# A change to a kernel

A Trainium2 kernel in Tile. Each change is traced through the code before it is run; then its result is given, and at the end why.

## The inputs

From the reference program:

~~~python
D_MODEL = 1024
BATCH = 1
SEQ = 256
DEPTH = 2
HEAD_DIM = 64
NSA_HEADS = 8
NSA_KV_HEADS = 2
NSA_GROUP = NSA_HEADS // NSA_KV_HEADS
RET_HEADS = 8
CMP_BLOCK = 32
CMP_STRIDE = 16
CMP_HIDDEN = 256
SEL_BLOCK = 64
N_SELECT = 16
N_LOCAL_SEL = 2
WINDOW = 512
Q_BLOCK = 128
RET_CHUNK = 128
D_FF = 3584
N_EXPERTS = 8
TOP_K = 2
PLE_DIM = 256
EPS = 1e-6
NEG_INF = -1e30
BIG = 1e9
N_DENSE = (DEPTH + 1) // 2
N_MOE = DEPTH // 2
NSA_Q_COLS = NSA_HEADS * HEAD_DIM
NSA_KV_COLS = NSA_KV_HEADS * HEAD_DIM
NSA_GATE_COLS = 3 * NSA_HEADS
RET_COLS = RET_HEADS * HEAD_DIM
SPLIT_SIZES = (NSA_Q_COLS,) + (NSA_KV_COLS,) * 6 + (NSA_GATE_COLS,) + (RET_COLS,) * 4
IN_COLS = NSA_Q_COLS + 6 * NSA_KV_COLS + NSA_GATE_COLS + 4 * RET_COLS
MIX_WIDTH = NSA_Q_COLS + RET_COLS
kernel_name = "hybrid_nsa_retention_moe_ple"
_drawn_inputs = setup_inputs
def setup_inputs(seed: int = 0) -> dict:
    key = jax.random.key(seed)
    k = jax.random.split(key, 21)
    nrm = lambda kk, shape, scale: jax.random.normal(kk, shape, jnp.float32) * scale
    gain = lambda kk, shape: 1.0 + 0.01 * jax.random.normal(kk, shape, jnp.float32)
    return {
        "x": nrm(k[0], (BATCH, SEQ, D_MODEL), 1.0),
        "p": nrm(k[1], (DEPTH, BATCH, SEQ, PLE_DIM), 1.0),
        "w_in": nrm(k[2], (DEPTH, D_MODEL, IN_COLS), D_MODEL ** -0.5),
        "w_out": nrm(k[3], (DEPTH, MIX_WIDTH, D_MODEL), MIX_WIDTH ** -0.5),
        "g_mix": gain(k[4], (DEPTH, D_MODEL)),
        "g_ffn": gain(k[5], (DEPTH, D_MODEL)),
        "g_ple": gain(k[6], (DEPTH, D_MODEL)),
        "g_final": gain(k[7], (D_MODEL,)),
        "cmp_pos": nrm(k[8], (DEPTH, 2, CMP_BLOCK, HEAD_DIM), 0.1),
        "cmp_w1": nrm(k[9], (DEPTH, 2, CMP_BLOCK, HEAD_DIM, CMP_HIDDEN), (CMP_BLOCK * HEAD_DIM) ** -0.5),
        "cmp_w2": nrm(k[10], (DEPTH, 2, CMP_HIDDEN, HEAD_DIM), CMP_HIDDEN ** -0.5),
        "ret_gn": gain(k[11], (DEPTH, RET_COLS)),
        "ffn_gate": nrm(k[12], (N_DENSE, D_MODEL, D_FF), D_MODEL ** -0.5),
        "ffn_up": nrm(k[13], (N_DENSE, D_MODEL, D_FF), D_MODEL ** -0.5),
        "ffn_down": nrm(k[14], (N_DENSE, D_FF, D_MODEL), D_FF ** -0.5),
        "moe_router": nrm(k[15], (N_MOE, D_MODEL, N_EXPERTS), D_MODEL ** -0.5),
        "moe_gate": nrm(k[16], (N_MOE, N_EXPERTS, D_MODEL, D_FF), D_MODEL ** -0.5),
        "moe_up": nrm(k[17], (N_MOE, N_EXPERTS, D_MODEL, D_FF), D_MODEL ** -0.5),
        "moe_down": nrm(k[18], (N_MOE, N_EXPERTS, D_FF, D_MODEL), D_FF ** -0.5),
        "ple_proj": nrm(k[19], (DEPTH, PLE_DIM, D_MODEL), PLE_DIM ** -0.5),
        "ple_gate": nrm(k[20], (DEPTH, D_MODEL, D_MODEL), D_MODEL ** -0.5),
    }
def setup_inputs(seed=0):
    import zlib
    import numpy as np
    out = dict(_drawn_inputs(seed))
    spreads = {}
    factors = {'g_ple': 200.0, 'g_final': 188.901, 'ret_gn': 10.033, 'g_ffn': 5.103, 'cmp_pos': 3.239}
    for name, (base, spread) in spreads.items():
        noise = np.random.default_rng([zlib.crc32(name.encode()), seed]).standard_normal(out[name].shape)
        drawn = base * np.exp(spread * noise) if base else spread * noise
        out[name] = __import__('jax').numpy.asarray(drawn.astype(out[name].dtype))
    for name, factor in factors.items():
        out[name] = (out[name] * factor).astype(out[name].dtype)
    return out
~~~

## The kernel

This version passes the check below. Parts that the changes do not touch are left out, as marked.

~~~python
from contextlib import ExitStack
import numpy as np
import concourse.bass as bass
import concourse.tile as tile
from concourse import mybir
from concourse._compat import with_exitstack
F32 = mybir.dt.float32
F32R = mybir.dt.float32r
I32 = mybir.dt.int32
AF = mybir.ActivationFunctionType
ALU = mybir.AluOpType
AX = mybir.AxisListType
S, D, FF, NE, PLE = 256, 1024, 3584, 8, 256
DEPTH = 2
KC = D // 128
NT = S // 128
FCH = FF // 512
CAP = 128
# ... lines 19 to 23 left out
def shape_constants():
    c = {}
    c["ident"] = np.eye(128, dtype=np.float32)
    p = np.arange(128)[:, None]
    k = np.arange(256)[None, :]
    dist = (128 + p - k).astype(np.float64)
    c["dist"] = np.where(dist >= 0, dist, BIG).astype(np.float32)
# ... lines 31 to 36 left out
    c["qscale"] = qs.reshape(128, 4)
    c["slopes"] = sl.reshape(128, 16)
# ... lines 39 to 49 left out
    c["cdist"] = np.where(ok, dc, BIG).astype(np.float32).reshape(128, 32)
    c["cmask"] = ok.astype(np.float32).reshape(128, 32)
    comb = np.zeros((4, 2, 16, 2, 16), np.float32)
    for g in range(2):
        for i in range(15):
            comb[:, g, i, g, i] = 1.0
    comb[:, 0, 15, :, :15] = 1.0
    c["comb"] = comb.reshape(128, 32)
    vm = np.zeros((4, 2, 16, 4, 2), np.float32)
    for a in range(4):
        for g in range(2):
            vm[a, g, :, a, g] = 1.0
    c["vmask"] = vm.reshape(128, 8)
    c["tri"] = (np.arange(128)[:, None] < np.arange(128)[None, :]).astype(np.float32)
# ... lines 64 to 70 stand in the diff
    for n in names:
        at[n] = (o, o + small[n].shape[1])
        o = at[n][1]
    return c, at
@with_exitstack
def trunk(ctx: ExitStack, tc: tile.TileContext, a, cst, at, out, stop=None):
    nc = tc.nc
    ctx.enter_context(nc.allow_non_contiguous_dma(reason="strided parameter loads")) if hasattr(
        nc, "allow_non_contiguous_dma") else None
    base = ctx.enter_context(tc.tile_pool(name="base", bufs=1))
    rawp = ctx.enter_context(tc.tile_pool(name="rawp", bufs=RAWS))
    hip = ctx.enter_context(tc.tile_pool(name="hip", bufs=PARTS))
    lop = ctx.enter_context(tc.tile_pool(name="lop", bufs=PARTS))
    nrm = ctx.enter_context(tc.tile_pool(name="nrm", bufs=1))
    small = ctx.enter_context(tc.tile_pool(name="small", bufs=2))
    psw = ctx.enter_context(tc.tile_pool(name="psw", bufs=4, space=bass.MemoryType.PSUM))
    psa = ctx.enter_context(tc.tile_pool(name="psa", bufs=4, space=bass.MemoryType.PSUM))
    def bank(n=512):
        w = psw.tile([128, 512], F32, name="w")
        return w
    def acc():
        w = psa.tile([128, 512], F32, name="acc")
        return w
# ... lines 94 to 99 stand in the diff
    one = small.tile([128, 128], F32, name="diag")
    nc.vector.memset(one, 1.0)
    nc.vector.tensor_copy(tri[:, 1], one)
    ones = tri[:, 1].bitcast(F32)
    rt = base.tile([128, KC, NE], F32, name="rt")
    def residual_in(N):
        nc.sync.dma_start(h[:, 0], a["x"][0, 0:128, :])
        nc.scalar.dma_start(ident, cst["pack"][:, 0:128])
        N.gains()
        for n in range(2):
            N.half(0, n)
    def rest_in(N):
        nc.sync.dma_start(h[:, 1], a["x"][0, 128:256, :])
        for n in range(2):
            N.half(1, n)
        nc.sync.dma_start(pack[:, 128:], cst["pack"][:, 128:])
        rows = nrm.tile([128, 128], F32, name="junk")
        nc.vector.memset(rows, 0.0)
        nc.scalar.dma_start(rows[0:8], a["ret_gn"].rearrange("i (c p) -> (i c) p", p=128))
        nc.scalar.dma_start(rows[8:72], a["cmp_pos"].rearrange("i k (j a) d -> (i k j) (a d)", a=2))
        return rows
    def transpose_rows(rows):
        pg = bank()
        nc.tensor.transpose(pg[:, 0:128], rows, ident)
        nc.scalar.copy(gT, pg[:, 0:128])
        nc.scalar.copy(tri[:, 0], K["tri"])
    marks = {}
    def load(src, shape):
        n = shape[0] * shape[1]
        raw = rawp.tile([128, 2048], F32, name="raw")
        v = raw[:, :n].rearrange("p (a b) -> p a b", b=shape[1])
        nc.sync.dma_start(v, src)
        return raw, v
    def order(i, before):
        if before is not None:
            tc.add_manual_dep(i.ins, before.ins.name,
# ... lines 136 to 157 stand in the diff
        order(nc.tensor.matmul(o, l[0], r[0], start=start, stop=False, skip_group_check=skip), behind)
        nc.tensor.matmul(o, l[0], r[1], start=False, stop=False, skip_group_check=skip)
        nc.tensor.matmul(o, l[1], r[0], start=False, stop=stop, skip_group_check=skip)
    def pair(x, *ix):
        return x[0].__getitem__(ix), x[1].__getitem__(ix)
    def rsqrt(v, n):
# ... lines 164 to 175 left out
    class Norm:
        def __init__(self, src):
            self.src = src
            self.g = nrm.tile([128, D], F32, name="gb")
            self.x = None
            self.ss = small.tile([128, NT, 2], F32, name="ss")
        def gains(self):
            nc.sync.dma_start(self.g, bass.AP(tensor=self.src.tensor, offset=self.src.offset, ap=[[0, 128], [1, D]]))
            return self
        def half(self, t, n):
            if self.x is None:
                self.x = nrm.tile([128, NT, D], F32, name="xn")
            ns = slice(n * 512, (n + 1) * 512)
            marks["x"] = nc.vector.tensor_tensor(self.x[:, t, ns], h[:, t, ns], self.g[:, ns], op=ALU.mult)
            junk = nrm.tile([128, 512], F32, name="junk")
            nc.scalar.activation(junk, h[:, t, ns], AF.Square, scale=1.0 / 32.0, accum_out=self.ss[:, t, n:n + 1])
        def begin(self):
            self.hi = nrm.tile([128, KC, S], F32R, name="xhi")
            self.lo = nrm.tile([128, KC, S], F32R, name="xlo")
            return self.hi, self.lo
        def tile(self, t):
            q = slice(t * 128, (t + 1) * 128)
            for b in range(KC // 4):
                p = bank()
                for j in range(4):
                    k = 4 * b + j
                    nc.tensor.transpose(p[:, j * 128:(j + 1) * 128], self.x[:, t, k * 128:(k + 1) * 128], ident)
                pv = p.rearrange("p (k s) -> p k s", k=4)
                ks = slice(4 * b, 4 * b + 4)
                nc.scalar.copy(self.hi[:, ks, q], pv)
                nc.vector.tensor_tensor(self.lo[:, ks, q], pv, self.hi[:, ks, q].bitcast(F32), op=ALU.subtract)
        def factors(self, t, times=()):
# ... lines 208 to 219 left out
            for j, c in enumerate((1.0,) + tuple(times)):
                nc.vector.tensor_scalar(r[:, j:j + 1], y, c * -3.0 / 256.0, None, op0=ALU.mult)
            return [r[:, j:j + 1] for j in range(1 + len(times))]
    def along(rs):
        p = bank()
        for t in range(NT):
            d = small.tile([128, 128], F32, name="diag")
            nc.vector.tensor_scalar(d, ident, rs[t], None, op0=ALU.mult)
            nc.tensor.matmul(p[:, t * 128:(t + 1) * 128], ones, d, start=True, stop=True)
        R = nrm.tile([128, S], F32, name="R")
        nc.vector.tensor_copy(R, p[:, 0:S])
        return R
    def to_pair(pool, src, shape, name, bufs=None):
        hi = pool.tile(shape, F32R, name=name + "h", bufs=bufs)
        lo = pool.tile(shape, F32R, name=name + "l", bufs=bufs)
        nc.scalar.copy(hi, src)
        nc.vector.tensor_tensor(lo, src, hi.bitcast(F32), op=ALU.subtract)
        return hi, lo
    def accumulate(src, nk, lhs, finish, early=None):
        po = [[acc(), acc()] for t in range(NT)]
        nu = nk // 2
        def one(t, n, u, kk, w):
            k = 2 * u + kk
            mm3(po[t][n], lhs(k, t), part(w, kk, slice(n * 512, (n + 1) * 512)),
                start=(k == 0), stop=(k == nk - 1))
        held = []
        for u in range(nu):
            w = weights(src(u), (2, 1024))
            held.append((u, w))
            if u < nu - 2 and not (early and u == 0):
                for t in range(NT):
                    if early and t:
                        early()
                        early = None
                    for v, w in held:
# ... lines 255 to 257 left out
                held = []
                yield
        for t in range(NT):
            for n in range(2):
                for u, w in held:
# ... lines 263 to 265 left out
    def residual(N, rs=None):
        def finish(t, n, p):
# ... lines 268 to 272 left out
            N.half(t, n)
        return finish
    def mixer(i, pool, N, after, between, then):
        x = N.begin()
        N.tile(0)
# ... lines 278 to 281 left out
        def proj_t(w, jobs):
            for u in range(2):
                for kk in range(4):
                    for o, sl, first in jobs:
                        mm3(o, part(w[u], kk, sl), pair(x, slice(None), 4 * u + kk),
                            start=(u == 0 and kk == 0 and first), stop=(u == 1 and kk == 3), skip=True)
        def proj(w, jobs, us=(0, 1), behind=None):
            for u in us:
                for kk in range(4):
                    for o, sl, t, first in jobs:
                        mm3(o, pair(x, slice(None), 4 * u + kk, slice(t * 128, (t + 1) * 128)),
                            part(w[u], kk, sl),
# ... lines 294 to 299 stand in the diff
            proj(w, [(o, slice(0, 512), t, True)])
            if t == 0:
                between()
                N.tile(1)
                f = [N.factors(t, (-1.0, 0.5, 0.125)) for t in range(NT)]
# ... lines 305 to 310 left out
        proj_t(w, [(pk[j], slice(j * 128, (j + 1) * 128), j % 2 == 0) for j in range(4)])
# ... lines 312 to 327 left out
        for br, src in ((2, pk[0]), (1, pk[1])):
            kz[br] = pool.tile([128, 2, S], F32, name=f"kz{br}")
            nc.gpsimd.memset(kz[br], 0.0)
            for g in range(2):
                gp = slice(g * 64, (g + 1) * 64)
                nc.vector.tensor_tensor(kz[br][gp, g], src[gp], R[gp], op=ALU.mult)
        w = cols(1024, 512)
        pq = [bank(), bank()]
        proj_t(w, [(pq[c // 2][:, (c % 2) * 256:(c % 2 + 1) * 256], slice(c * 128, (c + 1) * 128), c % 2 == 0)
                   for c in range(4)])
        qT = pool.tile([128, 4, S], F32, name="qT")
        for c in range(4):
            nc.vector.scalar_tensor_tensor(qT[:, c], pq[c // 2][:, (c % 2) * 256:(c % 2 + 1) * 256],
                                           K["qscale"][:, c:c + 1], R, op0=ALU.mult, op1=ALU.mult)
# ... lines 342 to 344 left out
        for kv in range(2):
            pu = acc()
            wv = a["cmp_w1"][i, kv].rearrange("(j a) d n -> (a d) j n", a=2)
            for u in range(2):
                raw, v = load(wv[:, 8 * u:8 * u + 8, :], (8, 256))
# ... lines 350 to 357 left out
            us.append(b)
        w = cols(1536, 280)
        pv = [acc(), acc()]
        jobs = [(pv[t][:, 0:280], slice(0, 280), t, True) for t in range(NT)]
        proj(w, jobs, (0,))
        pt = bank()
        for kv in range(2):
            for c in range(2):
                o = (kv * 2 + c) * 32
                nc.tensor.matmul(pt[:, o:o + 32], us[kv][:, c * 128:(c + 1) * 128], K["comb"], start=True, stop=True)
# ... lines 368 to 396 left out
        nc.vector.tensor_tensor(vb, pvr[:, None, 0:64].to_broadcast([128, 8, 64]),
                                K["vmask"][:, :, None].to_broadcast([128, 8, 64]), op=ALU.mult)
# ... lines 399 to 405 left out
        for t in range(NT):
            nc.vector.tensor_tensor(lc[:, t].rearrange("p c g n -> p (c g) n"),
                                    ps[:, t * 128:(t + 1) * 128].rearrange("p (h n) -> p h n", n=16),
                                    K["cdist"][:, None, t * 16:(t + 1) * 16].to_broadcast([128, 8, 16]), op=ALU.add)
        mc = pool.tile([128, 16], F32, name="mc")
        lcv = lc.rearrange("p t c g n -> p (t c g) n")
        nc.vector.tensor_tensor(lcv, lcv, K["slopes"][:, :, None].to_broadcast([128, 16, 16]), op=ALU.mult)
# ... lines 413 to 415 left out
        cm = K["cmask"].rearrange("p (t n) -> p t n", n=16)
# ... lines 417 to 427 left out
        for t in range(NT):
# ... lines 429 to 431 left out
            for bi, br in enumerate((2, 1)):
                for g in range(2):
                    P = pool.tile([128, 4, nk], F32, name="P", bufs=3)
                    mn = small.tile([128, 4], F32, name="mn")
                    sm = small.tile([128, 4], F32, name="sm")
                    for c2 in range(2):
# ... lines 438 to 443 left out
                        for j in range(2):
                            c = 2 * c2 + j
                            nc.vector.tensor_tensor_reduce(P[:, c], plv[:, j], K["dist"][:, 256 - nk:256], slope(g, c),
                                                           3e38, ALU.add, ALU.min, mn[:, c:c + 1])
                            nc.scalar.activation(P[:, c], P[:, c], AF.Exp, bias=mn[:, c:c + 1], scale=-1.0,
                                                 accum_out=sm[:, c:c + 1])
                    nc.vector.tensor_scalar(sm, sm, 1e-30, None, op0=ALU.max)
                    nc.vector.reciprocal(sm, sm)
                    nc.vector.tensor_tensor(sm, sm, gv[:, t, br, :, g], op=ALU.mult)
                    for c in range(4):
                        nc.vector.tensor_scalar(P[:, c], P[:, c], sm[:, c:c + 1], None, op0=ALU.mult)
                    for kc in range(t + 1):
                        pp = acc()
                        for c in range(4):
                            nc.tensor.transpose(pp[:, c * 128:(c + 1) * 128], P[:, c, kc * 128:(kc + 1) * 128], ident)
                        pT = pool.tile([128, 512], F32, name="pT", bufs=2)
                        if (g + kc) % 2:
                            nc.vector.tensor_copy(pT, pp)
                        else:
                            nc.scalar.copy(pT, pp)
# ... lines 464 to 466 left out
            if t == 0:
                ppt = acc()
                for t2 in range(NT):
                    nc.tensor.transpose(ppt[:, t2 * 128:(t2 + 1) * 128], lc[:, t2].rearrange("p c g n -> p (c g n)"), ident)
                pcT = pool.tile([128, NT, 128], F32, name="us0")
                nc.scalar.copy(pcT.rearrange("p t q -> p (t q)"), ppt[:, 0:256])
# ... lines 473 to 479 stand in the diff
        wq = cols(1816, 512)
        wb = [bank(), bank()]
        proj_t(wq, [(wb[c // 2][:, (c % 2) * 256:(c % 2 + 1) * 256], slice(c * 128, (c + 1) * 128), c % 2 == 0)
                    for c in range(4)])
        qrT = pool.tile([128, 4, S], F32, name="qrT")
# ... lines 485 to 488 left out
        proj_t(wk, [(wb[c // 2][:, (c % 2) * 256:(c % 2 + 1) * 256], slice(c * 128, (c + 1) * 128), c % 2 == 0)
                    for c in range(4)])
        krT = nrm.tile([128, 4, S], F32, name="gb")
# ... lines 492 to 495 left out
        jobs = [(wb[t], slice(0, 512), t, True) for t in range(2)]
        proj(wg_, jobs, (0,))
        proj(wg_, jobs, (1,), qk)
        sg = pool.tile([128, NT, 512], F32, name="qT")
        for t in range(NT):
            th = pool.tile([128, 512], F32, name="th")
            nc.scalar.activation(th, wb[t], AF.Tanh, scale=f[t][2])
            nc.vector.scalar_tensor_tensor(sg[:, t], th, 1.0, wb[t], op0=ALU.add, op1=ALU.mult)
        dec = nrm.tile([128, 2048], F32, name="xn")
# ... lines 505 to 526 left out
        for t in range(NT):
            p = acc()
            for hd in range(8):
                c, s = hd // 2, hd % 2
                e = slice(hd * 64, hd * 64 + 64)
# ... lines 532 to 543 left out
            cen.append(ce)
        mr_ = [pool.tile([128, 4, S], F32R, name=z) for z in ("vr", "xs")]
        wo = a["w_out"][i].rearrange("(k p) n -> p k n", p=128)
        prod = accumulate(lambda u: wo[:, 2 * u:2 * u + 2, :], KC,
                            lambda k, t: (pair(mns[t], slice(None), k) if k < 4 else
                                          pair(mr_, slice(None), k - 4, slice(t * 128, (t + 1) * 128))),
                            residual(after()))
        next(prod)
        next(prod)
        for t in range(NT):
# ... lines 554 to 558 left out
            nc.vector.tensor_tensor(cf, cf, sg[:, t], op=ALU.mult)
            p = bank()
            for c in range(4):
                nc.tensor.transpose(p[:, c * 128:(c + 1) * 128], cf[:, c * 128:(c + 1) * 128], ident)
# ... lines 563 to 571 left out
    def dense(i, pool, keep, N, after):
        x = N.begin()
        N.tile(0)
        N.tile(1)
        f = i // 2
        wg = a["ffn_gate"][f].rearrange("(k p) n -> p k n", p=128)
        wu = a["ffn_up"][f].rearrange("(k p) n -> p k n", p=128)
        wd = a["ffn_down"][f].rearrange("(k p) n -> p k n", p=128)
        def up(m):
            pb = {}
            for nm, src in (("g", wg), ("u", wu)):
                pb[nm] = [bank(), bank()]
                for u in range(2):
                    w = weights(src[:, 4 * u:4 * u + 4, m * 512:(m + 1) * 512], (4, 512))
                    for c in range(4):
                        o = pb[nm][c // 2][:, (c % 2) * 256:(c % 2 + 1) * 256]
                        for kk in range(4):
                            mm3(o, part(w, kk, slice(c * 128, (c + 1) * 128)),
                                pair(x, slice(None), 4 * u + kk), start=(u == 0 and kk == 0 and c % 2 == 0),
# ... lines 591 to 594 left out
            for c2 in range(2):
                sg = pool.tile([128, 512], F32, name="fs", bufs=2)
                nc.vector.tensor_tensor(sg.rearrange("p (c s) -> p c s", c=2), pb["g"][c2].rearrange("p (c s) -> p c s", c=2),
                                        R[0][:, None, :].to_broadcast([128, 2, S]), op=ALU.mult)
                nc.scalar.activation(sg, sg, AF.Silu)
                pr = pool.tile([128, 512], F32, name="fp", bufs=2)
                nc.vector.tensor_tensor(pr, sg, pb["u"][c2], op=ALU.mult)
                hs.append(to_pair(pool, pr, [128, 512], "fh", bufs=4))
            return hs
        H, rs, R = {}, [], []
        def scales():
            rs.extend(N.factors(t)[0] for t in range(NT))
            R.append(along(rs))
        def lhs(k, t):
            o = (k % 2) * 256 + t * 128
            return pair(H[k // 4][(k // 2) % 2], slice(None), slice(o, o + 128))
        down = accumulate(lambda u: wd[:, 2 * u:2 * u + 2, :], 4 * FCH, lhs, residual(after(), rs))
        for m in range(FCH):
            H[m] = up(m)
            if m:
                next(down)
                next(down)
        pp = ple_proj(i, pool, keep)
        for _ in down:
            pass
        return pp
    def ple_proj(i, pool, keep, name="pT", bufs=1):
        pin = nrm.tile([128, NT, PLE], F32, name="junk")
        nc.sync.dma_start(pin, a["p"][i, 0].rearrange("(t p) d -> p t d", p=128))
        pb = bank()
        for c in range(2):
            for t in range(NT):
                nc.tensor.transpose(pb[:, c * 256 + t * 128:c * 256 + (t + 1) * 128],
                                    pin[:, t, c * 128:(c + 1) * 128], ident)
        pT = to_pair(pool, pb, [128, 512], name, bufs)
        w = weights(a["ple_proj"][i].rearrange("(k p) n -> p k n", p=128), (2, 1024))
        pp = keep.tile([128, NT, D], F32, name="pp")
        for t in range(NT):
            for n in range(2):
                o = bank()
                for kk in range(2):
                    mm3(o, pair(pT, slice(None), slice(kk * 256 + t * 128, kk * 256 + (t + 1) * 128)),
                        part(w, kk, slice(n * 512, (n + 1) * 512)), start=(kk == 0), stop=(kk == 1))
                nc.scalar.activation(pp[:, t, n * 512:(n + 1) * 512], o, AF.Copy, scale=0.5)
        return pp
    def ple(i, pool, N, pp, after):
        x = N.begin()
        N.tile(0)
        nxt = after()
        rs = []
        def second():
            N.tile(1)
# ... lines 647 to 653 stand in the diff
            nc.vector.tensor_tensor(hs, hs, g, op=ALU.add)
            nxt.half(t, n)
# ... lines 656 to 662 stand in the diff
        rs = []
        gates = pool.tile([128, NT, NE, 2], F32, name="gate")
        pos = pool.tile([128, NT, NE], F32, name="pos")
        ovi = pool.tile([128, 1], I32, name="ovi")
        pl = acc()
        sel = pool.tile([128, NT, NE], F32R, name="sel")
        lg = pool.tile([128, NT, NE], F32, name="lg")
# ... lines 670 to 676 stand in the diff
            for b in range(KC // 4):
                p = bank()
# ... lines 679 to 685 stand in the diff
            marks["lT"] = nc.scalar.copy(lT[:, q], pl[0:NE, q])
# ... lines 687 to 692 stand in the diff
            mine = lg[:, t, :, None].to_broadcast([128, NE, NE])
            other = lg[:, t, None, :].to_broadcast([128, NE, NE])
            nc.vector.tensor_tensor(c1, other, mine, op=ALU.is_gt)
            nc.vector.tensor_tensor(c2, other, mine, op=ALU.is_equal)
            nc.vector.tensor_tensor(c2, c2, tie, op=ALU.mult)
            nc.vector.tensor_tensor(c1, c1, c2, op=ALU.add)
            nc.vector.tensor_reduce(rk, c1, axis=AX.X, op=ALU.add)
            marks["sel"] = nc.vector.tensor_scalar(sel[:, t], rk, 1.5, None, op0=ALU.is_lt)
            pp = bank()[:, 0:NE]
            nc.tensor.matmul(pp, tri[:, 0], sel[:, t], start=True, stop=(t == 0))
            if t:
                nc.tensor.matmul(pp, tri[:, 1], sel[:, 0], start=False, stop=True)
            nc.vector.scalar_tensor_tensor(pos[:, t], pp, 1.0, sel[:, t].bitcast(F32), op0=ALU.add, op1=ALU.mult)
            nc.vector.tensor_scalar(pos[:, t], pos[:, t], -1.0, None, op0=ALU.add)
        pc = bank()[:, 0:NE]
        for t in range(NT):
            nc.tensor.matmul(pc, tri[:, 1], sel[:, t], start=(t == 0), stop=(t == NT - 1))
        nc.vector.tensor_reduce(ovi, pc, axis=AX.X, op=ALU.max)
        for t in range(NT):
            nc.scalar.copy(xhi[:, t], N.x[:, t])
            nc.vector.tensor_tensor(xlo[:, t], N.x[:, t], xhi[:, t].bitcast(F32), op=ALU.subtract)
        def weigh():
# ... lines 715 to 717 left out
            nc.vector.tensor_tensor(gate, lg, mx[:, :, None].to_broadcast([128, NT, NE]), op=ALU.subtract)
            nc.scalar.activation(gate, gate, AF.Exp)
            nc.vector.tensor_tensor(gate, gate, sel.bitcast(F32), op=ALU.mult)
            nc.vector.tensor_reduce(mx, gate, axis=AX.X, op=ALU.add)
            nc.vector.reciprocal(mx, mx)
            nc.vector.tensor_tensor(gate, gate, mx[:, :, None].to_broadcast([128, NT, NE]), op=ALU.mult)
            for t in range(NT):
                nc.vector.tensor_copy(gates[:, t, :, 1], rs[t].to_broadcast([128, NE]))
# ... lines 726 to 738 stand in the diff
            G[2] = gs = xp.tile([128, 2, 3], F32, name="gs", bufs=3)
            p = bank()
            for j in range(2):
                for t in range(NT):
                    nc.tensor.matmul(p[:, 2 * j:2 * j + 2], sm[:, t, j].bitcast(F32), gates[:, t, 2 * e2 + j],
# ... lines 744 to 746 left out
        def back(G):
            sm = G[0]
            G[1] = sT = xp.tile([128, 2, S], F32R, name="selt")
            p = bank()
            for j in range(2):
                for t in range(NT):
                    nc.tensor.transpose(p[:, j * 256 + t * 128:j * 256 + (t + 1) * 128], sm[:, t, j].bitcast(F32), ident)
            nc.scalar.copy(sT.rearrange("p j s -> p (j s)"), p)
        def gather(G, k2, both=False):
            sm, _, _, xg = G
            for v, src in enumerate((xhi, xlo)):
                p = bank()
                for kk in range(2):
                    k = 2 * k2 + kk
                    for t in range(NT):
                        nc.tensor.matmul(p[:, kk * 256:(kk + 1) * 256], src[:, t, k * 128:(k + 1) * 128],
                                         sm[:, t].rearrange("p j s -> p (j s)"), start=(t == 0), stop=(t == NT - 1))
                pk = p.rearrange("p (k j s) -> p k j s", k=2, j=2)
                for j in range(2):
                    dst = xg[j][v][:, 2 * k2:2 * k2 + 2]
                    if both and v:
# ... lines 768 to 786 stand in the diff
                for kk in range(a):
                    yield a * u + kk, part(w, kk)
        def column(src, e, m, xg, ahead=None):
            o = bank()
            for k, w in stretches(src[e, :, :, m * 512:(m + 1) * 512], KC, 512):
                if ahead is not None and k % 2 == 0:
                    ahead(k // 2)
                mm3(o, pair(xg[e % 2], slice(None), k), w, start=(k == 0), stop=(k == KC - 1))
            return o
        def turn(sg):
# ... lines 797 to 805 stand in the diff
                        start=(m == 0 and c == 0), stop=(m == FCH - 1 and c == 3))
        def leave(p, g, y):
            nc.scalar.activation(y[0], p, AF.Copy, scale=g)
            nc.vector.scalar_tensor_tensor(y[1], p, g, y[0].bitcast(F32), op0=ALU.mult, op1=ALU.subtract)
        def scatter(st, y, hs):
            p = bank()[:, 0:hs.shape[-1]]
            nc.tensor.matmul(p, st, y[0], start=True, stop=False)
            nc.tensor.matmul(p, st, y[1], start=False, stop=True)
            nc.vector.tensor_tensor(hs, p, hs, op=ALU.add)
        def tiles(e, y, sT, after=None):
            for t in range(NT):
                for n in range(2):
                    scatter(sT[:, e % 2, t * 128:(t + 1) * 128], y[n], h[:, t, n * 512:(n + 1) * 512])
# ... lines 819 to 832 stand in the diff
                nc.sync.dma_start(raw, src)
                nc.scalar.copy(w[0], raw)
                nc.vector.tensor_tensor(w[1], raw, w[0].bitcast(F32), op=ALU.subtract)
            for e in range(NE):
                for t in range(NT):
                    nc.vector.tensor_scalar(sm[:, t, 0], K["slots"], float(CAP), pos[:, t, e:e + 1],
                                            op0=ALU.add, op1=ALU.is_equal)
                p = bank()
                for t in range(NT):
                    nc.tensor.transpose(p[:, t * 128:(t + 1) * 128], sm[:, t, 0].bitcast(F32), ident)
                nc.scalar.copy(st, p[:, 0:S])
                p = bank()
                for t in range(NT):
                    nc.tensor.matmul(p[:, 0:2], sm[:, t, 0].bitcast(F32), gates[:, t, e], start=(t == 0), stop=(t == NT - 1))
                nc.vector.tensor_copy(gs[:, 0, 0:2], p[:, 0:2])
                nc.vector.tensor_tensor(gs[:, 0, 2:3], gs[:, 0, 0:1], gs[:, 0, 1:2], op=ALU.mult)
                for v, src in enumerate((xhi, xlo)):
                    for k in range(KC):
                        p = bank()
                        for t in range(NT):
                            nc.tensor.matmul(p[:, 0:128], src[:, t, k * 128:(k + 1) * 128], sm[:, t, 0],
                                             start=(t == 0), stop=(t == NT - 1))
                        nc.scalar.copy(xg[:, v, k], p[:, 0:128])
                for m in range(FCH):
                    po = []
                    for src in (wg, wu):
                        po.append(bank())
                        for k in range(KC):
                            fetch(src[e, :, k, m * 512:(m + 1) * 512])
                            mm3(po[-1], (xg[:, 0, k], xg[:, 1, k]), w, start=(k == 0), stop=(k == KC - 1))
                    nc.scalar.activation(sg, po[0], AF.Silu, scale=gs[:, 0, 1:2])
                    nc.vector.tensor_tensor(sg, sg, po[1], op=ALU.mult)
                    p = bank()
                    for c in range(4):
                        nc.tensor.transpose(p[:, c * 128:(c + 1) * 128], sg[:, c * 128:(c + 1) * 128], ident)
                    nc.scalar.copy(fh[0], p)
                    nc.vector.tensor_tensor(fh[1], p, fh[0].bitcast(F32), op=ALU.subtract)
                    for c in range(4):
                        for n in range(2):
                            fetch(wd[e, :, 4 * m + c, n * 512:(n + 1) * 512])
                            mm3(pd[n], pair(fh, slice(None), slice(c * 128, (c + 1) * 128)), w,
                                start=(m == 0 and c == 0), stop=(m == FCH - 1 and c == 3))
                for b in range(4):
# ... lines 876 to 897 stand in the diff
                og = column(wg, e, m, G[3], None if e or m else ahead)
                if G[2] is None:
                    factors(0, G)
                if prev is not None:
                    pe, pm, psg, ppd, g = prev
                    hT = turn(psg)
                if left is not None:
# ... lines 905 to 935 stand in the diff
        tiles(e, y, G[1], N2.half)
    def finish():
        for t in range(NT):
            nc.sync.dma_start(out[0, t * 128:(t + 1) * 128, :], h[:, t])
    def row(name, i):
        return a[name][i:i + 1, :]
    box = {"mix": Norm(row("g_mix", 0))}
    residual_in(box["mix"])
    rows = []
    nc.sync.dma_start(rt, a["moe_router"][0].rearrange("(k p) e -> p k e", p=128))
    def later(key, src):
        def make():
            box[key] = Norm(src).gains()
# ... lines 949 to 955 stand in the diff
                  (lambda: transpose_rows(rows[0])) if i == 0 else lambda: None)
        if stop == f"mix{i}":
# ... lines 958 to 973 stand in the diff
            ple(i, pool if i % 2 else open_pool("plep"), box["ple"], pp,
                later("mix", row("g_mix", i + 1) if i + 1 < DEPTH else a["g_final"]))
        if stop == f"ple{i}":
            return finish()
    N = box["mix"]
    for t in range(NT):
        r = N.factors(t)[0]
        for n in range(2):
            y = N.x[:, t, n * 512:(n + 1) * 512]
# ... lines 983 to 987 left out
def arrays_of(inputs):
# ... lines 989 to 991 left out
    q = q.reshape(DEPTH, D, 2, 4, 64).transpose(0, 1, 3, 2, 4).reshape(DEPTH, D, 512)
    a["w_in"] = np.concatenate((vr, kw, ks, kc, vc, q, vs, vw, gl, qr, kr, gr), axis=2)
    w = a["w_out"].copy()
    w[:, :512] = a["w_out"][:, :512].reshape(DEPTH, 2, 4, 64, D).transpose(0, 2, 1, 3, 4).reshape(DEPTH, 512, D)
    a["w_out"] = w
    return a
def build(nc, a, stop=None):
    feed = {}
    def dram(name, v):
        feed[name] = v
        return nc.dram_tensor(name, v.shape, mybir.dt.from_np(v.dtype), kind="ExternalInput").ap()
    args = {n: dram("in_" + n, v) for n, v in a.items()}
    cs, at = shape_constants()
    cst = {n: dram("cst_" + n, v) for n, v in cs.items()}
    out = nc.dram_tensor("out_y", (1, S, D), F32, kind="ExternalOutput").ap()
    with tile.TileContext(nc) as tc:
        trunk(tc, args, cst, at, out, stop=stop)
# ... lines 1009 to 1016 left out
~~~

## The check

Each version is built for the chip and then run in the instruction-level simulator with its race detector on. The run must end, and the outputs must be finite and agree with the reference within bounds. A version can fail by a data race, a semaphore race, a deadlock, NaN or inf, wrong values, a read of memory that it has not written, or a refusal by the build. The simulator fills memory that was never written with NaN and refuses most reads of bytes that still belong to an earlier tile. Tile gives a tile its slot at its first write; tiles of one tag take their slots in the order in which the code first writes them, while other ready work may be reordered; a deadlock over slots is found when the kernel is built. The race detector takes semaphore waits and drains, with what follows from them, as order. Queue order serves between TensorE's matmuls and transposes, except in the row-tile case below; on another engine it does not order a compute instruction's write after an earlier compute instruction's read, whatever the distance. It also counts as data races, when nothing orders them, two engines on one PSUM bank and 32-partition quadrant, reads included; two matmuls from different row tiles of one tiling mode into one bank and quadrant; and two Pool instructions in which different Q7 cores both read or both write the same 16 partitions, the cores being counted from each operand's start partition. A wait on an engine's compute instruction covers its earlier compute instructions. Most reads of SBUF or PSUM bytes last written under another tensor's name are refused, padding included.

## Change 1, to the kernel above

~~~diff
--- before.py
+++ after.py
@@ -64,7 +64,7 @@
     c["slots"] = np.broadcast_to(np.arange(128, dtype=np.float32)[None], (128, 128)).copy()
     e = np.arange(8)
     c["tie"] = np.broadcast_to((e[None, :] < e[:, None]).astype(np.float32).reshape(1, 64), (128, 64)).copy()
-    names = ("ident", "qscale", "slopes", "cdist", "cmask", "comb", "vmask", "dist", "tri", "slots", "tie")
+    names = ("ident", "qscale", "slopes", "cdist", "cmask", "comb", "vmask", "dist", "tri", "tie", "slots")
     small = {n: c.pop(n) for n in names}
     c["pack"] = np.concatenate([small[n] for n in names], axis=1)
     at, o = {}, 0
@@ -94,6 +94,7 @@
     h = base.tile([128, NT, D], F32, name="h")
     pack = base.tile([128, cst["pack"].shape[1]], F32, name="pack")
     K = {n: pack[:, o0:o1] for n, (o0, o1) in at.items()}
+    K["free"] = pack[:, at["qscale"][0]:at["qscale"][0] + 512]
     ident = K["ident"]
     gT = base.tile([128, 128], F32, name="gT")
     tri = base.tile([128, 2, 128], F32R, name="tri")
@@ -136,22 +137,22 @@
                               mybir.DependencyInfo(mybir.DependencyClass.NoSync, mybir.DependencyReason.DATA),
                               reason="order")
         return i
-    def split(raws, shape, cuts=2, behind=()):
+    def split(raws, shape, behind=()):
         n = shape[0] * shape[1]
         hi = hip.tile([128, 2048], F32R, name="hi")
         lo = lop.tile([128, 2048], F32R, name="lo")
-        m = n // len(raws)
-        for j in range(cuts):
-            o = j * n // cuts
-            c = slice(o, o + n // cuts)
-            raw = raws[o // m][:, o % m:o % m + n // cuts]
+        o = 0
+        for j, raw in enumerate(raws):
+            c = slice(o, o + raw.shape[1])
+            o += raw.shape[1]
             b = behind[j] if j < len(behind) else (None, None)
             order(nc.scalar.copy(hi[:, c], raw), b[0])
             order(nc.vector.tensor_tensor(lo[:, c], raw, hi[:, c].bitcast(F32), op=ALU.subtract), b[1])
         return tuple(x[:, :n].rearrange("p (a b) -> p a b", b=shape[1]) for x in (hi, lo))
     def weights(src, shape, cuts=2, behind=()):
         raw, _ = load(src, shape)
-        return split([raw], shape, cuts, behind)
+        m = shape[0] * shape[1] // cuts
+        return split([raw[:, j * m:(j + 1) * m] for j in range(cuts)], shape, behind)
     def part(w, kk, cols=slice(None)):
         return pair(w, slice(None), kk, cols)
     def mm3(o, l, r, start, stop, skip=False, behind=None):
@@ -294,6 +295,7 @@
                             start=(u == 0 and kk == 0 and first), stop=(u == 1 and kk == 3), skip=True, behind=behind)
                         behind = None
         w = cols(0, 512)
+        mn0 = [pool.tile([128, 4, 128], F32R, name=z) for z in ("mnh", "mnl")]
         vr = pool.tile([128, NT, 512], F32, name="vr")
         for t in range(NT):
             o = bank()
@@ -473,7 +475,7 @@
             for c in range(4):
                 nc.tensor.matmul(pov[:, c], vb[:, 2 * c:2 * c + 2].rearrange("p g d -> p (g d)"), pcT[:, t],
                                  start=False, stop=(c == 3), skip_group_check=True)
-            mn_ = [pool.tile([128, 4, 128], F32R, name=z) for z in (("kz1", "kz2") if t else ("mnh", "mnl"))]
+            mn_ = [pool.tile([128, 4, 128], F32R, name=z) for z in ("kz1", "kz2")] if t else mn0
             nc.scalar.copy(mn_[0], pov)
             nc.vector.tensor_tensor(mn_[1], pov, mn_[0].bitcast(F32), op=ALU.subtract)
             mns.append(mn_)
@@ -647,7 +649,7 @@
             rs.extend(N.factors(t, (0.5,)) for t in range(NT))
         wg = a["ple_gate"][i].rearrange("(k p) n -> p k n", p=128)
         def finish(t, n, p):
-            g = pool.tile([128, 512], F32, name="fs", bufs=2)
+            g = pool.tile([128, 512], F32, name="fs", bufs=2 - i % 2)
             nc.scalar.activation(g, p, AF.Tanh, scale=rs[t][1])
             nc.vector.scalar_tensor_tensor(g, g, 1.0, pp[:, t, n * 512:(n + 1) * 512], op0=ALU.add, op1=ALU.mult)
             hs = h[:, t, n * 512:(n + 1) * 512]
@@ -656,7 +658,7 @@
         for _ in accumulate(lambda u: wg[:, 2 * u:2 * u + 2, :], KC,
                             lambda k, t: pair(x, slice(None), k, slice(t * 128, (t + 1) * 128)), finish, second):
             pass
-    def moe(i, pool, N, N2, aside):
+    def moe(i, pool, N, after, aside):
         f = i // 2
         xhi = nrm.tile([128, NT, D], F32R, name="xhi")
         xlo = nrm.tile([128, NT, D], F32R, name="xlo")
@@ -670,7 +672,6 @@
         lT = nrm.tile([NE, S], F32, name="R")
         tie = K["tie"].rearrange("p (e f) -> p e f", f=NE)
         plt = []
-        cmp = pool.tile([128, NT, 3, NE, NE], F32, name="selt")
         for t in range(NT):
             q = slice(t * 128, (t + 1) * 128)
             xt = []
@@ -679,7 +680,7 @@
                 for j in range(4):
                     k = 4 * b + j
                     nc.tensor.transpose(p[:, j * 128:(j + 1) * 128], N.x[:, t, k * 128:(k + 1) * 128], ident)
-                xt.append(pool.tile([128, 4, 128], F32, name=("fs", "fhh")[t], bufs=2))
+                xt.append(pool.tile([128, 4, 128], F32, name=("fs", "fhh", "fhl", "selm")[2 * t + b]))
                 marks["xt"] = nc.scalar.copy(xt[b].rearrange("p j s -> p (j s)"), p)
             for k in range(KC):
                 nc.tensor.matmul(pl[0:NE, q], rt[:, k, :], xt[k // 4][:, k % 4], start=(k == 0), stop=(k == KC - 1))
@@ -687,6 +688,7 @@
             rs.append(N.factors(t)[0])
             plt.append(bank()[:, 0:NE])
             nc.tensor.transpose(plt[t], lT[:, q], ident[0:NE, 0:NE])
+        cmp = pool.tile([128, NT, 3, NE, NE], F32, name="fs")
         for t in range(NT):
             nc.vector.tensor_scalar(lg[:, t], plt[t], rs[t], None, op0=ALU.mult)
             c1, c2, rk = cmp[:, t, 0], cmp[:, t, 1], cmp[:, t, 2, 0]
@@ -726,13 +728,14 @@
         wg, wu = (a[n][f].rearrange("e (k p) n -> e p k n", p=128) for n in ("moe_gate", "moe_up"))
         wd = a["moe_down"][f].rearrange("e (k p) n -> e p k n", p=128)
         xp = pool
-        def select(e2):
-            sm = xp.tile([128, NT, 2, 128], F32R, name="selm")
+        def chosen():
+            return xp.tile([128, NT, 2, 128], F32R, name="selm")
+        def select(e2, sm):
             for t in range(NT):
                 for j in range(2):
                     marks["selm"] = nc.vector.tensor_scalar(sm[:, t, j], K["slots"], pos[:, t, 2 * e2 + j:2 * e2 + j + 1],
                                                             None, op0=ALU.is_equal)
-            xg = [[xp.tile([128, KC, 128], F32R, name="xg" + z, bufs=3) for z in "hl"] for j in range(2)]
+            xg = [[xp.tile([128, KC, 128], F32R, name=f"xg{(2 * e2 + j) % 3}{z}") for z in "hl"] for j in range(2)]
             return [sm, None, None, xg]
         def factors(e2, G):
             sm = G[0]
@@ -768,19 +771,21 @@
                         nc.vector.tensor_copy(dst, pk[:, :, j])
                     else:
                         nc.scalar.copy(dst, pk[:, :, j])
-        early, cuts, count = [], [1], [0]
+        early, cuts, count, held = [], [1], [0], {}
         def fetch(src, raws):
-            m = src.shape[1] // len(raws)
-            for j, raw in enumerate(raws):
-                nc.sync.dma_start(raw.rearrange("p (a b) -> p a b", b=src.shape[2]), src[:, j * m:(j + 1) * m])
+            k = 0
+            for raw in raws:
+                v = raw.rearrange("p (a b) -> p a b", b=512)
+                nc.sync.dma_start(v, src[:, k:k + v.shape[1]])
+                k += v.shape[1]
             return raws
         def stretches(src, rows, n):
             a = 2048 // n
             for u in range(rows // a):
                 v = src[:, a * u:a * u + a, :]
                 how = (2, early.pop(0)) if early else (cuts[0],)
-                if count[0] in spare:
-                    w = split(fetch(v, spare[count[0]]()), (a, n), 2, *how[1:])
+                if count[0] in held:
+                    w = split(held[count[0]], (a, n))
                 else:
                     w = weights(v, (a, n), *how)
                 count[0] += 1
@@ -797,9 +802,9 @@
             p = bank()
             for c in range(4):
                 nc.tensor.transpose(p[:, c * 128:(c + 1) * 128], sg[:, c * 128:(c + 1) * 128], ident)
-            return to_pair(xp, p, [128, 512], "fh", bufs=2)
-        def down(e, m, hT, pd):
-            for c, w in stretches(wd[e, :, 4 * m:4 * m + 4, :], 4, D):
+            return to_pair(xp, p, [128, 512], "fh")
+        def down(m, rows, hT, pd):
+            for c, w in rows:
                 for n in range(2):
                     mm3(pd[n], pair(hT, slice(None), slice(c * 128, (c + 1) * 128)),
                         pair(w, slice(None), slice(n * 512, (n + 1) * 512)),
@@ -819,14 +824,15 @@
                     if after is not None:
                         after(t, n)
         def spill():
-            sm = xp.tile([128, NT, 2, 128], F32R, name="selm")
+            sm = chosen()
             st = nrm.tile([128, S], F32R, name="R")
             gs = xp.tile([128, 2, 3], F32, name="gs", bufs=3)
             xg = nrm.tile([128, 2, KC, 128], F32R, name="xn")
             raw = nrm.tile([128, 512], F32, name="junk")
-            wt = xp.tile([128, 3, 512], F32R, name="pp")
-            sg = xp.tile([128, 512], F32, name="fs", bufs=2)
-            fh = [xp.tile([128, 512], F32R, name="fh" + z, bufs=2) for z in "hl"]
+            wt = xp.tile([128, 3, 512], F32R, name="space")
+            sg = xp.tile([128, 512], F32, name="xg0l")
+            fh = xp.tile([128, 2, 512], F32R, name="xg0h")
+            fh = fh[:, 0], fh[:, 1]
             pd = [acc(), acc()]
             w, y = (wt[:, 0], wt[:, 1]), (wt[:, 2, 0:256], wt[:, 2, 256:512])
             def fetch(src):
@@ -876,22 +882,22 @@
                     leave(pd[b // 2][:, (b % 2) * 256:(b % 2 + 1) * 256], gs[:, 0, 2:3], y)
                     for t in range(NT):
                         scatter(st[:, t * 128:(t + 1) * 128], y, h[:, t, b * 256:(b + 1) * 256])
-        xg = [xp.tile([128, 1024], F32, name="xg" + z, bufs=3) for z in "hl"]
-        spare = {0: lambda: xg, 11: lambda: [xp.tile([128, 2048], F32, name="pp")],
-                 12: lambda: [nrm.tile([128, 2048], F32, name="xn")]}
         prev = left = None
-        G = nxt = select(0)
+        G = nxt = select(0, chosen())
         late = marks["lT"], marks["selm"]
         early += [((None, marks["mr"]),) * 2, ((marks["xt"], marks["x"]), late), (late, late), (), (), ()]
+        spare = [[xp.tile([128, 1024], F32, name="xg2" + z) for z in "hl"], [nrm.tile([128, 2048], F32, name="xn")],
+                 [nrm.tile([128, 1024], F32, name="gb"), nrm.tile([128, 512], F32, name="junk"),
+                  xp.tile([128, 512], F32, name="selt")], [xp.tile([128, 2048], F32, name="pp")],
+                 [xp.tile([128, 1536], F32, name="space"), K["free"]]]
+        held.update((6 * m - 2, fetch(wg[0, :, 0:4, m * 512:(m + 1) * 512], v)) for m, v in enumerate(spare, 2))
         def ahead(k2):
             for b in ((0, 1), (2,), (3,), ())[k2]:
                 gather(G, b, True)
         weigh()
         for e in range(NE):
-            if e == 3:
+            if e == 1:
                 flag = nc.values_load(ovi[0:1, 0:1], min_val=0, max_val=S)
-                with tc.If(flag > CAP):
-                    spill()
             G = nxt if e % 2 == 0 else G
             pd = [acc(), acc()]
             for m in range(FCH):
@@ -905,31 +911,36 @@
                     tiles(*left)
                     left = None
                 ou = column(wu, e, m, G[3])
-                sg = xp.tile([128, 512], F32, name="fs", bufs=2)
+                sg = xp.tile([128, 512], F32, name="fs")
                 nc.scalar.activation(sg, og, AF.Silu, scale=G[2][:, e % 2, 1:2])
                 nc.vector.tensor_tensor(sg, sg, ou, op=ALU.mult)
-                if m == 2 and e % 2 == 0:
+                if m == 0 and e % 2:
                     back(G)
                 if e % 2 and e + 1 < NE:
                     if m == 1:
-                        nxt = select(e // 2 + 1)
+                        nxt = select(e // 2 + 1, chosen())
                         factors(e // 2 + 1, nxt)
                     elif 2 <= m < 6:
                         gather(nxt, m - 2)
-                if e == NE - 1 and m == 2:
-                    aside(xp)
                 if prev is not None:
-                    down(pe, pm, hT, ppd)
+                    down(pm, stretches(wd[pe, :, 4 * pm:4 * pm + 4, :], 4, D), hT, ppd)
                     if pm == FCH - 1:
                         y = nrm.tile([128, 2, 2, 512], F32R, name="xn")
                         y = [(y[:, n, 0], y[:, n, 1]) for n in range(2)]
                         for n in range(2):
                             leave(ppd[n], g[2][:, pe % 2, 2:3], y[n])
                         left = (pe, y, g[1])
+                if e == NE - 1 and m == 2:
+                    N2 = after()
+                    aside(xp)
                 prev = (e, m, sg, pd, G)
         cuts[0] = 2
-        down(e, m, turn(sg), pd)
-        y = [xp.tile([128, 2, 512], F32R, name="xg" + z, bufs=3) for z in "hl"]
+        hT = turn(sg)
+        last = list(stretches(wd[e, :, 4 * m:4 * m + 4, :], 4, D))
+        with tc.If(flag > CAP):
+            spill()
+        down(m, last, hT, pd)
+        y = [xp.tile([128, 2, 512], F32R, name=f"xg{NE % 3}{z}") for z in "hl"]
         y = [(v[:, 0], v[:, 1]) for v in y]
         for n in range(2):
             leave(pd[n], G[2][:, e % 2, 2:3], y[n])
@@ -949,7 +960,7 @@
             return box[key]
         return make
     for i in range(DEPTH):
-        with tc.tile_pool(name="mixp", bufs=1) as pool:
+        with tc.tile_pool(name="mixp", bufs=1, reuse_waits="tile") as pool:
             N = box["mix"]
             mixer(i, pool, N, later("ffn", row("g_ffn", i)),
                   (lambda: rows.append(rest_in(N))) if i == 0 else lambda: None,
@@ -958,16 +969,15 @@
             return finish()
         with ExitStack() as ctx1:
             def open_pool(name):
-                return ctx1.enter_context(tc.tile_pool(name=name, bufs=1))
+                return ctx1.enter_context(tc.tile_pool(name=name, bufs=1, reuse_waits="tile"))
             if i % 2 == 0:
                 keep = open_pool("keep")
-                with tc.tile_pool(name="ffnp", bufs=1) as pool:
+                with tc.tile_pool(name="ffnp", bufs=1, reuse_waits="tile") as pool:
                     pp = dense(i, pool, keep, box["ffn"], later("ple", row("g_ple", i)))
             else:
                 pool = open_pool("moep")
                 kept = []
-                later("ple", row("g_ple", i))()
-                moe(i, pool, box["ffn"], box["ple"], lambda xp: kept.append(ple_proj(i, xp, pool, "fh", 2)))
+                moe(i, pool, box["ffn"], later("ple", row("g_ple", i)), lambda xp: kept.append(ple_proj(i, xp, pool, "fh")))
                 pp = kept[0]
             if stop == f"ffn{i}":
                 return finish()
~~~

### Trace

1. The hunks, in order.
- `names`: `tie` and `slots` swap places in `pack`.
- `K["free"]`: a 512-column view of `pack`.
- `split`/`weights`: pieces are sized by each `raw`.
- `mn0`: the `tile()` calls for `mnh`, `mnl` move up.
- `ple.finish`: `fs` has one slot when i = 1.
- `moe` takes `after`; `xt` uses `fs`, `fhh`, `fhl`, `selm`; `cmp` moves to `fs`.
- `select`: `xg` becomes six single-slot tags.
- `fetch`/`stretches`: `held` replaces `spare`.
- `turn`: `fh` has one slot; `down` takes `rows`.
- `spill`: new tags `space`, `xg0l`, `xg0h`.
- Five prefetches; `flag` is loaded at e = 1.
- `back`, `after()` and `aside` move; the `If` moves behind the loop; the last `y` goes to `xg2`.
- Four pools get `reuse_waits="tile"`.

2. Columns of `pack`: ident 0:128, qscale 128:132, slopes 132:148, cdist 148:180, cmask 180:212, comb 212:244, vmask 244:252, dist 252:508 (`k` has 256 values), tri 508:636, tie 636:700, slots 700:828. `free` is 128:640. Does the DMA destroy a constant still needed? It covers qscale to tri and tie 636:640. The mixer of i = 1 is the last user of the attention constants, and `K["tri"]` was copied by `nc.scalar.copy(tri[:, 0], K["tri"])`. `tie` is read only in `tensor_tensor(c2, c2, tie, ...)`, which stands before `held.update`; that is a write after a read on the tile `pack`, for which Tile emits the wait. `slots`, read later by `select` and `spill`, and `ident` lie outside 128:640. The swap in `names` is what keeps `slots` whole.

3. `split`. `weights` with n = 2048 and cuts = 2 gives pieces 0:1024 and 1024:2048; cuts = 1 gives one piece. The held lists are 1024+1024, 2048, 1024+512+512, 2048 and 1536+512, each 2048. In `fetch` these are rows 2+2, 4, 2+1+1, 4 and 3+1 of `wg[0, :, 0:4, ...]`. The copies are F32 to F32 on the sync queue, with no cast. Every column of `hi` and `lo` is written.

4. Keys of `held`: 6m − 2 for m = 2..6 gives 10, 16, 22, 28, 34. At e = 0, m = 0 the gate column uses counts 0, 1 and the up column 2, 3, with no `down`. At m = 1 the gate uses 4, 5, up 6, 7 and `down` (a = 2, four rows) 8, 9. At m = 2 the gate's u = 0 is count 10, that is rows 0:4 and columns 1024:1536, as fetched. Each later m adds 6, so count 34 is the gate's u = 0 at m = 6. The six `early` entries are popped at counts 0 to 5, so no held stretch needs `behind`. Data and keys agree.

5. Borrowed tags: is the earlier tile finished, and when is the next written?
- `xg2h/l`: new; read at count 10; next written by `gather` at e = 1, m = 2.
- `xn`: `N.x` is last read by the `xhi`/`xlo` split, earlier in the code; read at count 16; next is `y` at e = 1, m = 0.
- `gb`, `junk`: last used by `N.half`; read at count 22; next are `after()` and `pin` at e = 7, m = 2. The old early `later("ple", ...)()` would have held `gb`, and it is removed.
- `selt`: `cmp` has left it; read at count 22 (e = 0, m = 4); `back` now first runs at e = 1, m = 0.
- `pp`, `space`: read at counts 28 and 34; next are `ple_proj` and `spill`.
The tags used inside `weigh` (lines 715 to 717) are left out. In the printed lines each next writer follows the last read.

6. `back` and `left`. At e = 1, m = 0 `back(G)` sets `G[1]` before `left = (pe, y, g[1])` with pe = 0, and `g` is the same list. `tiles` runs at m = 1. `back` reads `sm` one trip before `chosen()` is rewritten at m = 1. For pe = 1, `left` is set at e = 2, m = 0 and consumed at m = 1; the next `selt` write is at e = 3, m = 0. At e = 7, m = 0 `back` serves both pe = 6 and the final `tiles(e, y, G[1], N2.half)`. One slot suffices.

7. Single slots for `fs` and `fh`. In routing, t = 0 uses `fs`, `fhh` and t = 1 uses `fhl`, `selm`; all four are read by the router matmuls before `cmp` or `select(0, ...)` write. In the loop `turn(psg)` reads the old `fs` before the new `sg` is written, and `down` reads `hT` before the next `turn`. Would `ple_proj` take `fhh` while `hT` is live? `aside(xp)` now stands after `down`, which closes that. `bufs=None` in a pool of one matches the default 1 of `ple_proj`, and `2 - i % 2` gives 1 in `moep`.

8. `xg` rotation: expert e uses `xg{e % 3}`. At e = 1 the gather writes xg2 and xg0 while xg1 is read; expert 0 is finished. At e = 5 it writes xg0 and xg1 while xg2 is read. The final `y` takes xg2 (8 % 3), free since e = 5, with 2 × 512 = 1024 elements, the size of the tag.

9. The `If` after the loop. Live at that point: `hT` in `fhh`/`fhl`, two `hi`/`lo` pairs in `last`, `pd` of e = 7, `G[1]`, `G[2]`, `pp`, `N2.g`. `PARTS` is left out; `accumulate` also keeps two pairs in its own `held` for its last loop. `spill` asks for `selm` (last read at e = 7, m = 0), `R`, a `gs` slot of three, `xn` (released by `tiles` at m = 1; `N2.x` comes only in `half`), `junk`, `space` and `xg0h/l` (expert 6 finished). None of these is live. Of four `acc` slots `pd` holds two and `spill` takes the other two. The Trainium skill, "PSUM — Partial Sum Buffer", states that `first_mm` clears the bits of its own bank only, so the open group of e = 7 survives and `down(m, last, hT, pd)` accumulates onto it. `spill` adds into `h` before `N2.half` reads it, and `flag` is defined from e = 1.

10. Space. `space` adds 1536 × 4 = 6144 bytes per partition; `fs`, `fhh` and `fhl` each lose 2048, also 6144. `xg` stays at six slots of 4096. The pool does not grow.

11. `mn0`: the slot comes at the first write, still `nc.scalar.copy(mn_[0], pov)` at t = 0, so the values are unchanged. For `reuse_waits="tile"`, when a pool reuses the bytes of a closed one, no printed line shows a read before a write in the new tiles.

12. Weighing. No printed line yields a fault. The riskiest new access is the DMA into `K["free"]`, which overlaps `tie` at 636:640; it is closed because the only read of `tie` precedes `held.update` and `slots` now starts at 700. The remaining risk lies in the pool option and in the tags of the omitted lines of `weigh`. The version is expected to pass.

Verdict before the run: it passes the check (chance of passing: 70 in 100).

### Result

The version passed the check.

## Why change 1 passed

A near version deadlocked:

~~~text
DeadlockException: Deadlock detected!
Tile selm_8527 (needed by I-8526, BassTileConditionalBlock from kernel.py::900) is waiting for a slot of tag 'selm' (without tag= or offset=, a tile's tag is its name) of pool 'moep' (bufs=1); all of that tag's slots are held by selm_6916.
Tile hi_18207 (needed by I-18209, InstTensorCopy from kernel.py::149) is waiting for a slot of tag 'hi' (without tag= or offset=, a tile's tag is its name) of pool 'hip' (bufs=3); all of that tag's slots are held by hi_18143, hi_18161, hi_18189.
[cut]
~~~

From that version to this one:

~~~diff
--- before.py
+++ after.py
@@ -804,6 +804,6 @@
                 nc.tensor.transpose(p[:, c * 128:(c + 1) * 128], sg[:, c * 128:(c + 1) * 128], ident)
             return to_pair(xp, p, [128, 512], "fh")
-        def down(e, m, hT, pd):
-            for c, w in stretches(wd[e, :, 4 * m:4 * m + 4, :], 4, D):
+        def down(m, rows, hT, pd):
+            for c, w in rows:
                 for n in range(2):
                     mm3(pd[n], pair(hT, slice(None), slice(c * 128, (c + 1) * 128)),
@@ -830,7 +830,8 @@
             xg = nrm.tile([128, 2, KC, 128], F32R, name="xn")
             raw = nrm.tile([128, 512], F32, name="junk")
-            wt = xp.tile([128, 3, 512], F32R, name="pp")
-            sg = xp.tile([128, 512], F32, name="fs")
-            fh = [xp.tile([128, 512], F32R, name="fh" + z) for z in "hl"]
+            wt = xp.tile([128, 3, 512], F32R, name="space")
+            sg = xp.tile([128, 512], F32, name="xg0l")
+            fh = xp.tile([128, 2, 512], F32R, name="xg0h")
+            fh = fh[:, 0], fh[:, 1]
             pd = [acc(), acc()]
             w, y = (wt[:, 0], wt[:, 1]), (wt[:, 2, 0:256], wt[:, 2, 256:512])
@@ -896,8 +897,6 @@
         weigh()
         for e in range(NE):
-            if e == 3:
+            if e == 1:
                 flag = nc.values_load(ovi[0:1, 0:1], min_val=0, max_val=S)
-                with tc.If(flag > CAP):
-                    spill()
             G = nxt if e % 2 == 0 else G
             pd = [acc(), acc()]
@@ -925,5 +924,5 @@
                         gather(nxt, m - 2)
                 if prev is not None:
-                    down(pe, pm, hT, ppd)
+                    down(pm, stretches(wd[pe, :, 4 * pm:4 * pm + 4, :], 4, D), hT, ppd)
                     if pm == FCH - 1:
                         y = nrm.tile([128, 2, 2, 512], F32R, name="xn")
@@ -937,5 +936,9 @@
                 prev = (e, m, sg, pd, G)
         cuts[0] = 2
-        down(e, m, turn(sg), pd)
+        hT = turn(sg)
+        last = list(stretches(wd[e, :, 4 * m:4 * m + 4, :], 4, D))
+        with tc.If(flag > CAP):
+            spill()
+        down(m, last, hT, pd)
         y = [xp.tile([128, 2, 512], F32R, name=f"xg{NE % 3}{z}") for z in "hl"]
         y = [(v[:, 0], v[:, 1]) for v in y]
~~~

The easiest place to break was where `with tc.If(flag > CAP): spill()` stands. The rule comes from the message: the block needs a free slot of each tag from which `spill` takes a new tile, so no earlier tile of a one-slot tag from which `spill` takes a new tile may have a reader that is held behind the block.

The near version had the block at `e == 3`. There the `selm` tile from `select(1, chosen())` at e = 1, m = 1 still has a reader behind it: `back(G)` now runs at `m == 0 and e % 2`. That tile is likely `selm_6916`, which `selm_8527` waits on; the wait on `hi` likely follows from it. Tile found this while building, so no program resulted. The earlier kernel also had the block at e = 3, protected by `if m == 2 and e % 2 == 0: back(G)`, which finished with `selm` at e = 2.

Here the block follows the loop, and `selm` is last read at e = 7, m = 0. At that point `hT` (`fhh`, `fhl`) and `pp` are live, so `spill` takes `space`, `xg0l` and `xg0h` instead; `pp`, `fhh` and `fhl` there would likely deadlock too (not run), while `fs`, which `xg0l` replaces, is already free after `turn(sg)`. It takes two `acc` slots beside the two of `pd`.

The trace in hindsight. Step 9 decided it: it listed what is live at the `If` and found `selm` "last read at e = 7, m = 0". Step 1 miscounts: five pools get `reuse_waits="tile"` (`mixp`, `keep`, `ffnp`, `moep`, `plep`), not four. Step 6 moved `back` without noting that this forbids the block at e = 3, which the near version shows. Steps 5 and 9 rested on left-out lines (`weigh`, `PARTS`); the message gives `hip` three slots in the near version, of which `last` holds two. Step 10's sum rested on sizes seen only in printed uses. The pass settles these doubts and `reuse_waits="tile"` for the build and the simulator on these inputs, not for the chip; whether the body of `spill` executed is not shown.

To carry over. When a conditional block or the last reader of a one-slot tag is moved, list every tag the block allocates and confirm that the current tile of each one-slot tag has no reader behind the block, and that a tag with several slots has enough of them free.
